# A change to a kernel

A Trainium2 kernel in raw Bass. Each change is traced through the code before it is run; then its result is given, and at the end why.

## The inputs

From the reference program:

~~~python
D_MODEL = 1024
BATCH = 1
SEQ = 512
DEPTH = 2
N_A_LAYERS = DEPTH // 2
N_B_LAYERS = DEPTH - N_A_LAYERS
MLSTM_HEADS = 8
MLSTM_QK_DIM = D_MODEL // 2 // MLSTM_HEADS
MLSTM_V_DIM = D_MODEL // MLSTM_HEADS
MLSTM_CHUNK = 64
MLSTM_SPLITS = [MLSTM_HEADS * MLSTM_QK_DIM, MLSTM_HEADS * MLSTM_QK_DIM, MLSTM_HEADS * MLSTM_V_DIM,
                MLSTM_HEADS * MLSTM_V_DIM, MLSTM_HEADS, MLSTM_HEADS]
MLSTM_IN = sum(MLSTM_SPLITS)
FOX_HEADS = 16
FOX_HEAD_DIM = D_MODEL // FOX_HEADS
FOX_BLOCK = 128
D_FF = 2816
CONV_WIDTH = 3
EPS = 1e-6
GRID_W = 64
CTX_LEN = 256
CHUNK = 128
A_GROUPS = 4
A_W = D_MODEL // 2
A_GROUP_DIM = A_W // A_GROUPS
B_HEAD_DIM = 64
B_W = D_MODEL // 2
B_HEADS = B_W // B_HEAD_DIM
WIN_H = 8
WIN_W = 16
MIX_IN = 2 * A_W + 3 * B_W
MIX_OUT = A_W + B_W
CONV_K = 31
CONV_W = D_MODEL
FFN = 4 * D_MODEL
N_EVEN = (DEPTH + 1) // 2
N_ODD = DEPTH // 2
NEG = -1e30
_drawn_inputs = setup_inputs
def setup_inputs(seed=0):
    out = dict(first_inputs(seed))
    for name, value in second_inputs(seed + 1).items():
        if name != "x":
            out[name + "_2"] = value
    return out
def setup_inputs(seed=0):
    import zlib
    import numpy as np
    out = dict(_drawn_inputs(seed))
    spreads = {}
    factors = {'ctx_2': 7.063,
     'c_ctx_2': 3.069,
     'norm_g_2': 3.366,
     'ln_v_g_2': 8.0,
     'b_sp_2': 7.914,
     'rpb_2': 64.0,
     'b_pw1_2': 35.934,
     'b_dw_2': 26.412,
     'ln_c_g_2': 41.724,
     'ln_c_b_2': 64.0,
     'b_pw2_2': 64.0}
    for name, (base, spread) in spreads.items():
        noise = np.random.default_rng([zlib.crc32(name.encode()), seed]).standard_normal(out[name].shape)
        drawn = base * np.exp(spread * noise) if base else spread * noise
        out[name] = __import__('jax').numpy.asarray(drawn.astype(out[name].dtype))
    for name, factor in factors.items():
        out[name] = (out[name] * factor).astype(out[name].dtype)
    return out
~~~

## The kernel

This version passes the check below. Parts that the changes do not touch are left out, as marked.

~~~python
from contextlib import ExitStack
import concourse.bass as bass
from concourse import mybir
ALU = mybir.AluOpType
ACT = mybir.ActivationFunctionType
AX = mybir.AxisListType
F32 = mybir.dt.float32
F32R = mybir.dt.float32r
P = 128
T = 512
TB = T // P
D = 1024
DT = D // P
CTX = 256
# ... lines 15 to 20 stand in the diff
FF2 = 4096
SLOTS = 4
KC = 4
GC = 256
CONV_K = 31
PAD = CONV_K // 2
# ... lines 27 to 45 left out
VBLOCKS = -(-VROWS // P)
# ... lines 47 to 61 left out
MIX_STAGES = ["m_q0", "m_k0", "m_v0", "m_o0", "m_v1", "m_o1", "m_q1", "m_k1", "m_v2", "m_o2", "m_v3", "m_o3"]
# ... lines 63 to 66 left out
MIX_PAIRS = 4
# ... lines 68 to 71 left out
def linear_plan():
# ... lines 73 to 90 left out
    for name, n, k in stages:
        plan[name] = dict(name=name, groups=n, ktiles=k, chunk=c, group=g)
# ... lines 93 to 95 left out
FILLS = ["pre0", "mlstm", "ffn0", "kv", "pre1", "fox", "ffn1", "ctx", "even", "mix", "mlp0", "odd", "conf", "mlp1"]
FILL = {name: 8 * i for i, name in enumerate(FILLS)}
# ... lines 98 to 108 left out
READY = {name: 8 * i for i, name in enumerate(f for f in FILLS if f not in ("mlstm", "fox", "mix", "conf", "ffn0", "ffn1", "kv", "pre0"))}
HIDDEN = {"f0": 0, "f1": 22, "s0": 44, "s1": 60}
def build(nc, a, out, consts):
    plan, chunks = linear_plan()
    with ExitStack() as ctx:
# ... lines 114 to 134 left out
        S = at("S", 188 * K, [P, 4, T])
# ... lines 136 to 147 left out
        ident = small("ident", [P, P])
# ... lines 149 to 184 left out
        o_tm = at("o_tm", 16 * K, [P, TB, D])
# ... lines 186 to 226 left out
        G = ctx.enter_context(nc.psum_tensor("G", [P, 4, 512], F32))
        M = ctx.enter_context(nc.psum_tensor("M", [P, 4, 512], F32))
# ... lines 229 to 235 left out
        h_lo = sem("h_lo")
# ... lines 237 to 290 left out
        ml = {k: sem(f"ml_{k}") for k in ("bc", "n1", "e", "s", "p", "num", "den", "ss", "z", "f", "y", "t")}
        fx = {k: sem(f"fx_{k}") for k in ("bc", "n0", "s", "m", "e", "p", "t", "pt", "o", "y")}
        na = {k: sem(f"na_{k}") for k in ("s", "m", "e", "p", "t", "pt", "o", "y")}
        (rp_dma, tb_t, tb_r, tb_b, sg_y, nv_t, nv_c, tb_e, ctx_dma, ct_t, ct_c, wsp_dma, sg_t, sg_w, sg_dg, sg_bc, sg_b, sg_v,
         sg_r, sg_n, sg_m, glu_a, cv_d, cv_s, cv_m, cv_t, cv_y, cv_w, cv_pe, cv_v, cv_a, cv_x, cv_h, fin_t, fin_m, fin_c) = [
            sem(k) for k in ("rp_dma tb_t tb_r tb_b sg_y nv_t nv_c tb_e ctx_dma ct_t ct_c wsp_dma sg_t sg_w sg_dg sg_bc sg_b "
                             "sg_v sg_r sg_n sg_m glu_a cv_d cv_s cv_m cv_t cv_y cv_w cv_pe cv_v cv_a cv_x cv_h fin_t fin_m "
                             "fin_c").split()]
# ... lines 299 to 306 left out
        def wait_read(eng, name, g):
            n = group_of(name, g)
            eng.wait_ge(pair_read[n % 2], n // 2 + 1)
        def wait_all_read(eng, name):
            last = plan[name]["groups"] - 1
            wait_read(eng, name, last - 1)
            wait_read(eng, name, last)
# ... lines 314 to 317 left out
        def keep_warm(pe, name):
            for _ in range(WARM.get(name, 0)):
                pe.matmul(M[:, 2, 0:GC], ident[:], VT[:, 0:GC], start=True, stop=True, skip_group_check=True)
        ident4 = ident[:].unsqueeze(1).to_broadcast([P, TB, P])
        def h_ready_wait(eng, name, t):
            eng.wait_ge(h_ready, READY[name] + t + 1)
        def fill_act(act, name, ready, shift, after, n=T, after_upper=None, tiles=range(DT)):
# ... lines 325 to 341 left out
        def fill_dve(dve, name, produce, shift, after, n=T, after_upper=None):
            def low(t):
                if t == KC and after_upper:
                    dve.wait_ge(chunk_used, after_upper)
                dve.wait_ge(h_hi, FILL[name] + t + 1)
# ... lines 347 to 351 left out
                ins.then_inc(h_lo, 1)
            if after:
                dve.wait_ge(chunk_used, after)
            for t in range(DT):
                if FILL[name] + t - 3 > 0:
                    dve.wait_ge(h_lo, FILL[name] + t - 3)
# ... lines 358 to 367 left out
        def squares_act(act, name, src, stage):
            st = plan[stage]
            first = 8 * NORM[name]
            def evacuate(i, p, g):
                if not in_last(stage, g):
                    wait_read(act, stage, g)
                for m in range(2):
# ... lines 375 to 377 left out
                    if in_last(stage, g):
                        if m == 0:
                            act.wait_ge(bank_sum, LAST_SUMS[stage])
                        elif name in PIPED:
# ... lines 382 to 384 left out
                    if name in PIPED and g == 3 and m:
                        act.activation(SQ[:, m, LEFT], src[:, g * 2 + m, LEFT], ACT.Square).then_inc(left_sq, 1)
                        wait_read(act, stage, g)
                        act.activation(SQ[:, m, RIGHT], src[:, g * 2 + m, RIGHT], ACT.Square).then_inc(n_sq, 1)
                        continue
                    act.activation((SQ if g else SA)[:, m:m + 1, :], src[:, ds(g * 2 + m, 1), :],
                                   ACT.Square).then_inc(n_sq, 1)
            return evacuate
        def squared_banks(act, stage, name, p, g):
            for m in range(2):
# ... lines 395 to 397 left out
                if m:
                    act.activation(SQ[:, m, LEFT], G[:, 2 * p + m, LEFT], ACT.Square).then_inc(left_sq, 1)
                    act.activation(SQ[:, m, RIGHT], G[:, 2 * p + m, RIGHT], ACT.Square).then_inc(n_sq, 1)
                else:
                    act.activation(SQ[:, m, :], G[:, 2 * p + m, :], ACT.Square).then_inc(n_sq, 1)
# ... lines 403 to 414 left out
        def norm_act(act, name, src, ready, blocks=TB, scale=1.0 / D):
            i, n = NORM[name], blocks * P
            for t in range(DT if src is not None else 0):
# ... lines 418 to 420 left out
                act.activation(SQ[:, t % 2, 0:n], src[:, t, 0:n], ACT.Square).then_inc(n_sq, 1)
# ... lines 422 to 435 left out
        def unscaled_act(act, name, source, weight, after):
            first = 8 * NORM[name]
            for t in range(DT):
                act.wait_ge(x_ready, RESIDS[source] + t + 1)
                act.wait_ge(n_ss, first + t - 1)
                act.activation(SQ[:, t % 2, :], X[:, t, :], ACT.Square).then_inc(n_sq, 1)
# ... lines 442 to 445 left out
        def stored_squares_act(act, name, source, weight, after, behind):
            for t in range(DT):
# ... lines 448 to 451 left out
                act.activation(squared[:, t, :], X[:, t, :], ACT.Square).then_inc(n_sq, 1)
# ... lines 453 to 458 left out
        def unscaled_dve(dve, name, weight, t):
            dve.wait_ge(h_hi, FILL[name] + t + 1)
            dve.scalar_tensor_tensor(H_lo[:, t, :], X[:, t, :], weight(t), H_hi[:, t, :], ALU.mult,
                                     ALU.subtract).then_inc(h_lo, 1)
# ... lines 463 to 469 left out
        def pre_dve(dve, name, src, gain, shift, after, blocks=TB):
# ... lines 471 to 499 left out
        def split_hi(act, chunk):
            j = chunk % SLOTS
            act.wait_ge(raw_landed[j], 32 * (chunk // SLOTS + 1))
            act.wait_ge(chunk_used, chunk + 1)
            act.activation(w_hi[:, j, :], raw[:, j, :], ACT.Copy).then_inc(hi_done, 1)
        def split_lo(dve, chunk):
# ... lines 506 to 517 stand in the diff
                    yield
                if evacuate:
                    if not last:
                        eng.wait_ge(chunk_used, 2 * n + 6 + (g == 0 and name in PAIRED_FIRST))
                    evacuate(g // 2, n % 2, g)
                    yield
        def in_last(name, g):
            return name in LAST_BANKS and g == plan[name]["groups"] - 1
        def last_bank_wait(eng, name, g, m):
            if m == 0:
                eng.wait_ge(bank_done, LAST_BANKS[name])
            else:
                eng.wait_ge(chunk_used, 2 * group_of(name, g) + 6)
        def held(eng, name, split):
            split(eng, 2 * group_of(name, plan[name]["groups"] - 1) + 5)
        def groups(eng, name, split, evacuate, spare=None):
            finish(group_steps(eng, name, split, evacuate, spare))
# ... lines 535 to 548 left out
        def ffn1_act(act, layer):
# ... lines 550 to 552 left out
            for part in range(3):
                def up(i, p, g):
# ... lines 555 to 568 left out
                    if layer == 1 and part == 2 and g < 4:
                        for t in (2 * g, 2 * g + 1):
                            act.wait_ge(ct_c, t + 1)
                            act.wait_ge(n_ss, 8 * NORM["ctx"] + t - 1)
                            act.activation(ct_sq[:, t % 2, :], ct[:, t, :], ACT.Square).then_inc(n_sq, 1)
                steps = group_steps(act, f"f{layer}_up{part}", split_hi, up)
# ... lines 575 to 579 left out
                if part == 2:
                    act.preload_act_table_set(LN_EXP)
# ... lines 582 to 587 left out
                groups(act, f"f{layer}_down{part}", split_hi,
                       (down, None, squares_act(act, f"fpost{layer}", Y, f"f{layer}_down2"))[part])
        def ffn1_dve(dve, link, layer, spare=None):
            base = HIDDEN[f"f{layer}"]
            cw = ROW["ffn_conv_w"] + 132 * layer
            for part in range(3):
# ... lines 594 to 620 left out
                groups(dve, f"f{layer}_up{part}", split_lo, up,
                       (lambda j: spare(j) if j == 0 else None) if spare and part else None)
# ... lines 623 to 647 left out
                groups(dve, f"f{layer}_down{part}", split_lo, down if part else None, spare)
# ... lines 649 to 687 left out
        def pool_mod(pool):
            pool.wait_ge(h_lo, FILL["pre0"] + 8)
# ... lines 690 to 702 left out
            pool.wait_ge(h_lo, FILL["even"] + 8)
# ... lines 704 to 724 left out
        def mod_columns(pe, layer):
            count = 3 if layer else 4
            pe.wait_ge(mod_e, 4 * layer + count)
            for r in range(count):
                for q in range(4):
                    first = 16 * r + q
                    mm = pe.matmul(M[:, 3, first:first + 13:4], mod_source(r)[:, q * P:q * P + P], ident[:, 0:P:32],
# ... lines 732 to 759 left out
        def mlstm_pe(pe, linear, linear_units, gate_rows, from_h, squares_behind):
            h0 = from_h("pre0")
            mode = {"q": "F", "k": "F", "v": "T", "o": "T"}
            def row_turns():
                pe.wait_ge(row_c, 2)
                for q, r in enumerate((4, 2)):
                    for b in range(TB):
                        mm = pe.transpose(M[:, 3, (q * TB + b) * 8:(q * TB + b) * 8 + 8],
                                          mrows[0:8, r, b * P:b * P + P], ident[0:8, 0:8])
                mm.then_inc(row_t, 1)
            def rows_of(q):
                if q:
                    pe.wait_ge(ml["p"], 8 * q)
                else:
                    pe.wait_ge(log_c, 1)
                for e in range(2):
                    h = 2 * q + e
                    pe.matmul(M[:, e, :], sel_x[0:40, h:h + 1].to_broadcast([40, P]), m_row[:], start=True,
                              stop=True).then_inc(ml["bc"], 1)
            def scores(q, piece):
                if piece == 0:
                    wait_read(pe, f"m_q{q // 2}", 0)
                    wait_read(pe, f"m_k{q // 2}", 0)
                    pe.wait_ge(ml["e"], 8 * q + 7)
                else:
                    pe.wait_ge(ml["p"], 8 * q + (2, 6)[piece - 1])
                for s, col in (((0, 0),), ((1, 0), (3, 3 * P)), ((2, 0),))[piece]:
                    for e in range(2):
                        hs = slice(HP * e, HP * e + HP)
                        mm = pe.matmul(M[:, e, col:col + T - s * P], mK[hs, q, s * P:s * P + P], mQ[hs, q, s * P:T],
                                       start=(col == 0), stop=True, skip_group_check=True)
# ... lines 791 to 819 stand in the diff
                    next(units)
                    pe.wait_ge(setup_c, 2)
                    pe.wait_ge(n_sd, NORM["pre0"] + 1)
                    for b in range(TB):
                        mm = pe.transpose(M[:, 1, b:b + 1], log_row[0:1, b * P:b * P + P], ident[0:1, 0:1])
                    mm.then_inc(log_t, 1)
# ... lines 826 to 833 left out
            work = woven()
            for q in range(MIX_PAIRS):
                for slot, count in enumerate(WOVEN_UNITS[q]):
                    for _ in range(count):
                        next(work)
                    if slot < 3:
                        scores(q, slot)
                    if slot == 3:
                        if q < MIX_PAIRS - 1:
                            rows_of(q + 1)
                        else:
# ... lines 845 to 859 stand in the diff
                g = int(name[3])
                if name[2] == "q":
                    def out(i, p, _):
                        act.activation(two(mQ, g), G[:, 2 * p:2 * p + 2, :], ACT.Copy,
                                       scale=0.125).then_inc(pair_read[p], 1)
                elif name[2] == "k":
                    def out(i, p, _):
                        act.activation(two(mK, g), G[:, 2 * p:2 * p + 2, :], ACT.Copy).then_inc(pair_read[p], 1)
                elif name[2] == "v":
# ... lines 869 to 876 left out
                        one.then_inc(pair_read[p], 1)
                else:
                    def out(i, p, _):
                        for b in range(TB):
                            one = act.activation(o_tm[:, b, g * GC:g * GC + GC], tokens_out(p)[:, b], ACT.Sigmoid,
                                                 scale=token_root[:, b:b + 1])
# ... lines 883 to 889 stand in the diff
            act.wait_ge(log_t, 1)
            act.activation(log_T[:], M[:, 1, 0:TB], ACT.Copy).then_inc(log_c, 1)
            act.wait_ge(log_c, 1)
            act.activation(token_root[:], log_T[:], ACT.Exp, scale=-0.5).then_inc(log_c, 1)
            act.wait_ge(row_d, 1)
            act.activation(mrows[0:8, 2, :], mrows[0:8, 2, :], ACT.Exp).then_inc(row_a, 1)
# ... lines 896 to 902 left out
            def decays(h):
                act.wait_ge(ml["bc"], h + 1)
                act.wait_ge(ml["n1"], h + 1)
                for s in range(TB):
# ... lines 907 to 909 left out
                        one = act.activation(part[:, P:T - s * P], M[:, h % 2, (s + 1) * P:T], ACT.Exp, bias=bias,
                                             scale=-1.0)
                    one.then_inc(ml["e"], 1)
            def squares(h):
                act.wait_ge(ml["num"], h + 1)
# ... lines 915 to 921 stand in the diff
                act.wait_ge(ml["z"], h + 1)
                act.activation(n3[:, h, :], n2[:, h, :], ACT.Ln, scale=1.0 / P).then_inc(ml["f"], 1)
                act.wait_ge(ml["f"], 2 * h + 1)
                act.activation(n3[:, h, :], n3[:, h, :], ACT.Exp, scale=-0.5).then_inc(ml["f"], 1)
            def woven():
                for name in MIX_WOVEN:
                    yield from evacuations(name)
            act.preload_act_table_set(LN_EXP)
# ... lines 930 to 932 left out
            work, taken = woven(), 0
            def follow(q, slot):
                nonlocal taken
                for _ in range(woven_steps(q, slot, 3) - taken):
                    next(work)
# ... lines 938 to 943 stand in the diff
                    factor(h)
# ... lines 945 to 956 stand in the diff
                act.wait_ge(ml["t"], t + 1)
                act.activation(H_hi[:, t, :], turned(t), ACT.Copy, scale=vt("mlstm_norm", t)).then_inc(h_hi, 1)
        def low_turned(dve, tiles):
            for t in tiles:
                dve.wait_ge(h_hi, FILL["mlstm"] + t + 1)
# ... lines 962 to 968 stand in the diff
            dve.wait_ge(n_row, NORM["pre0"] + 1)
            dve.tensor_tensor(mrows[0:8, 1, :], M[32:40, 2, :], root[32:40, :], ALU.mult)
            link(dve.tensor_tensor(mrows[0:8, 5, :], M[96:104, 2, :], root[96:104, :], ALU.mult))
            link(dve.scalar_tensor_tensor(mrows[0:8, 1, :], mrows[0:8, 1, :], b_m[:, 1:2], mrows[0:8, 5, :], ALU.add,
                                          ALU.add))
# ... lines 974 to 984 left out
            keys = lows("m_k0")
# ... lines 986 to 993 left out
            dve.tensor_copy(sel_x[0:32, :], ident[0:32, 0:16])
            dve.tensor_copy(sel_x[32:48, :], ident[32:48, 32:48])
# ... lines 996 to 1001 left out
            finish(lows("m_v0"))
# ... lines 1003 to 1008 left out
            finish(lows("m_o0"))
            finish(lows("m_v1"))
            def masked(h):
                dve.wait_ge(ml["bc"], h + 1)
                if h >= 2:
                    dve.wait_ge(ml["ss"], h - 1)
# ... lines 1015 to 1018 left out
                one.then_inc(ml["n1"], 1)
            masked(0)
            masked(1)
            finish(lows("m_o1"))
            def weighted(h, s, piece, col):
                q, e = h // 2, h % 2
                dve.wait_ge(ml["s"], 3 * q + piece)
                dve.wait_ge(ml["e"], 8 * q + 4 * e + s + 1)
                part = m_part(h, s)
# ... lines 1028 to 1038 stand in the diff
                dve.scalar_tensor_tensor(n2[:, h, :], n1[:, h, :], EPS * P, stat[:, h, 0:4], ALU.mult,
                                         ALU.add).then_inc(ml["z"], 1)
            def output(h):
                dve.wait_ge(ml["f"], 2 * h + 2)
# ... lines 1043 to 1049 stand in the diff
                for name in MIX_WOVEN:
                    yield from lows(name)
            work, taken = woven(), 0
            def follow(q, slot):
                nonlocal taken
                for _ in range(woven_steps(q, slot, 2) - taken):
                    next(work)
                    taken += 1
            for q in range(MIX_PAIRS):
                for piece, parts in ((1, ((0, 0),)), (2, ((1, 0), (3, 3 * P))), (3, ((2, 0),))):
                    for e in range(2):
# ... lines 1061 to 1078 stand in the diff
        WOVEN_STEPS = (8 * 7 - FOX_AHEAD) // 2
        xl_at = [0, P, 3 * P, 6 * P]
        def units_by(step):
            return min(FOX_AHEAD + 2 * (step + 1), 8 * 7)
        def evacuated_by(step, each):
            done = units_by(step) if step >= 0 else FOX_AHEAD
# ... lines 1085 to 1098 left out
        def fox_pe(pe, linear, linear_units, from_h, squares_behind):
            def scores(n):
# ... lines 1101 to 1105 left out
                elif n > FOX_TWICE:
                    pe.wait_ge(fx["m"], 2 * n - 2)
                elif n:
# ... lines 1109 to 1114 left out
            def turn(n, e):
                b = n % TB
                if 2 * n + e:
                    pe.wait_ge(fx["pt"], 2 * n + e)
                pe.wait_ge(fx["p"], 2 * n + e + 1)
                for s in range(b + 1):
                    place = s if e == 0 else b - s
                    mm = pe.transpose(M[:, 2, place * P:place * P + P], probs(e, b)[:, s * P:s * P + P], ident[:])
                mm.then_inc(fx["t"], 1)
# ... lines 1124 to 1134 left out
            def row(h):
                if h == 0:
                    pe.wait_ge(row_c, 5)
                elif h // 2 >= 3:
# ... lines 1139 to 1150 left out
            work = woven()
            next(work)
            next(work)
            wait_all_read(pe, "kv_k")
            scores(0)
            next(work)
            next(work)
            outs = linear_units("x_out", H_hi, H_lo, need=from_h("fox"), behind=squares_behind("post1"), every=1)
            def unit(n):
                if n < WOVEN_STEPS:
                    next(work)
            for n in range(FOX_STEPS):
                q, b = n // TB, n % TB
                if n == WOVEN_STEPS:
                    finish(work)
# ... lines 1166 to 1168 left out
                if n >= 2:
                    turn(n - 2, 0)
# ... lines 1171 to 1173 left out
                if n >= 2:
                    turn(n - 2, 1)
# ... lines 1176 to 1180 left out
            for n in (FOX_STEPS - 2, FOX_STEPS - 1):
                for e in range(2):
                    turn(n, e)
# ... lines 1184 to 1187 left out
        def fox_act(act):
# ... lines 1189 to 1191 left out
            def evacuations(name):
# ... lines 1193 to 1203 left out
                return group_steps(act, name, split_hi, out)
            act.wait_ge(mod_s, 1)
            keys = group_steps(act, "kv_k", split_hi, None)
# ... lines 1207 to 1231 left out
            def turned(n, e):
                q, b = n // TB, n % TB
                if b == 0 and q:
                    act.wait_ge(fx["o"], q)
                act.wait_ge(fx["t"], 2 * n + e + 1)
                act.activation(turned_probs(e, b), M[:, 2, 0:(b + 1) * P].rearrange("p (s n) -> p s n", n=P),
                               ACT.Copy).then_inc(fx["pt"], 1)
# ... lines 1239 to 1244 left out
            act.preload_act_table_set(EXP_TANH)
# ... lines 1246 to 1251 left out
            work, taken = woven(), 0
            for n in range(FOX_STEPS):
                q, b = n // TB, n % TB
                exps(n, 0)
                if n >= 2:
                    turned(n - 2, 0)
                exps(n, 1)
                if n >= 2:
                    turned(n - 2, 1)
                if b < 2 and q < FOX_PAIRS - 1:
                    row(2 * (q + 1) + b)
                for _ in range(evacuated_by(n - 1, 3) - taken):
                    next(work)
                    taken += 1
                if n == WOVEN_STEPS:
                    finish(work)
# ... lines 1268 to 1270 left out
            for e in range(2):
                turned(FOX_STEPS - 2, e)
            mixed(6)
            for e in range(2):
                turned(FOX_STEPS - 1, e)
            mixed(7)
            act.preload_act_table_set(LN_EXP)
        def fox_dve(dve, link):
            def produce(t):
                if t >= KC:
                    dve.wait_ge(h_lo, FILL["pre1"] + t - 3)
                dve.scalar_tensor_tensor(S[:, t % 4, :], X[:, t, :], vt("norm_mix_pre", 8 + t), root, ALU.mult,
                                         ALU.mult).then_inc(h_ready, 1)
            def low(t):
                dve.wait_ge(h_hi, FILL["pre1"] + t + 1)
                dve.tensor_tensor(H_lo[:, t, :], S[:, t % 4, :], H_hi[:, t, :], ALU.subtract).then_inc(h_lo, 1)
# ... lines 1287 to 1289 left out
            lows = group_steps(dve, "kv_k", split_lo, keys_out)
# ... lines 1291 to 1299 left out
            next(lows)
            next(lows)
            next(lows)
# ... lines 1303 to 1307 left out
            next(lows)
            next(lows)
            next(lows)
# ... lines 1311 to 1313 left out
            next(lows)
            next(lows)
            next(lows)
# ... lines 1317 to 1321 left out
            next(lows)
            for t in range(KC, DT):
                low(t)
            finish(lows)
# ... lines 1326 to 1356 left out
            def mixed(t):
                dve.wait_ge(h_hi, FILL["fox"] + t + 1)
                dve.tensor_tensor(H_lo[:, t, :], Y[:, t, :], H_hi[:, t, :], ALU.subtract).then_inc(h_lo, 1)
            masked(0)
            finish(group_steps(dve, "x_q0", split_lo, None))
            masked(1)
            def woven():
                for name in FOX_STAGES[1:]:
                    yield from group_steps(dve, name, split_lo, None)
            work, taken = woven(), 0
            for n in range(FOX_STEPS):
# ... lines 1368 to 1378 left out
                for _ in range(evacuated_by(n - 2, 2) - taken):
                    next(work)
                    taken += 1
                if n == WOVEN_STEPS + 1:
                    finish(work)
# ... lines 1384 to 1415 left out
        def bias_rows_pe(pe):
            pe.wait_ge(rp_dma, 64)
            pe.transpose(M[:, 2, 0:120], rp[:], ident[0:120, 0:120]).then_inc(tb_t, 1)
# ... lines 1419 to 1442 left out
        def gating_turns(pe):
            pe.wait_ge(wsp_dma, 16)
            for g in range(4):
                mm = pe.transpose(M[:, 2, g * P:g * P + P], S[:, 0, g * P:g * P + P], ident[:])
# ... lines 1447 to 1501 left out
        def near_pe(pe, linear, linear_units, from_h, squares_behind):
            even = from_h("even")
            def scores(n):
# ... lines 1505 to 1510 left out
                elif n > NEAR_TWICE:
                    pe.wait_ge(na["m"], 2 * n - 2)
                elif n:
# ... lines 1514 to 1524 left out
            def turn(n, e):
                b = n % TB
                if 2 * n + e:
                    pe.wait_ge(na["pt"], 2 * n + e)
                pe.wait_ge(na["p"], 2 * n + e + 1)
                for s in range(4):
                    col = (s + 2 * (b == 0)) % 4 * P
                    mm = pe.transpose(M[:, 2, s * P:s * P + P], nL[e][b][:, col:col + P], ident[:])
                mm.then_inc(na["t"], 1)
# ... lines 1534 to 1558 left out
            for g in range(2):
                wait_read(pe, "n_v", g)
                for b in range(TB):
                    for m in range(2):
                        col = GC * (b % 2) + P * m
                        mm = pe.transpose(M[:, 2 * g + b // 2, col:col + P], nVF[:, 2 * g + m, b * P:b * P + P], ident[:])
# ... lines 1565 to 1573 left out
            work = woven()
            next(work)
# ... lines 1576 to 1578 left out
            next(work)
            outs = linear_units("n_out", H_hi, H_lo, need=from_h("mix"), behind=squares_behind("mlp0"), every=1)
            for n in range(NEAR_STEPS):
                q, b = n // TB, n % TB
                if n == 6:
                    finish(work)
                if NEAR_UNITS[n]:
                    next(work)
                if b == 2 and q:
                    values(q - 1)
                if n >= 2:
                    turn(n - 2, 0)
                for _ in range(NEAR_UNITS[n] - 1):
                    next(work)
                if n in (10, 11, 13, 15):
                    next(outs)
                if n >= 2:
                    turn(n - 2, 1)
# ... lines 1597 to 1599 left out
            for n in (NEAR_STEPS - 2, NEAR_STEPS - 1):
                for e in range(2):
                    turn(n, e)
# ... lines 1603 to 1606 left out
        def near_act(act):
            def evacuations(name):
# ... lines 1609 to 1620 left out
                return group_steps(act, name, split_hi, out)
# ... lines 1622 to 1634 left out
            def turned(n, e):
                q, b = n // TB, n % TB
                if b == 0 and q:
                    act.wait_ge(na["o"], q)
                act.wait_ge(na["t"], 2 * n + e + 1)
                act.activation(nPT[e][:, :, b * P:b * P + P], M[:, 2, :].rearrange("p (s n) -> p s n", n=P),
                               ACT.Copy).then_inc(na["pt"], 1)
# ... lines 1642 to 1649 left out
            act.preload_act_table_set(LN_EXP)
# ... lines 1651 to 1654 left out
            groups(act, "n_v", split_hi, values_out)
# ... lines 1656 to 1669 left out
            work, taken = woven(), 0
            for n in range(NEAR_STEPS):
                exps(n, 0)
                if n >= 2:
                    turned(n - 2, 0)
                exps(n, 1)
                if n >= 2:
                    turned(n - 2, 1)
                for _ in range(near_by(n - 1, 3) - taken):
                    next(work)
                    taken += 1
                if n == 8:
                    finish(work)
# ... lines 1683 to 1685 left out
            for e in range(2):
                turned(NEAR_STEPS - 2, e)
            mixed(6)
            for e in range(2):
                turned(NEAR_STEPS - 1, e)
            mixed(7)
        def near_dve(dve, link):
            gating_stats(dve, link)
            groups(dve, "n_v", split_lo, None)
            gating_centred(dve, link)
            finish(group_steps(dve, "n_q0", split_lo, None))
# ... lines 1697 to 1701 left out
            finish(group_steps(dve, "n_k0", split_lo, None))
# ... lines 1703 to 1725 left out
            def mixed(t):
                dve.wait_ge(h_hi, FILL["mix"] + t + 1)
                dve.tensor_tensor(H_lo[:, t, :], Y[:, t, :], H_hi[:, t, :], ALU.subtract).then_inc(h_lo, 1)
            def woven():
                for name in ("n_q1", "n_k1"):
                    yield from group_steps(dve, name, split_lo, None)
            work, taken = woven(), 0
            for n in range(NEAR_STEPS):
# ... lines 1734 to 1741 left out
                for _ in range(near_by(n - 2, 2) - taken):
                    next(work)
                    taken += 1
                if n == 8:
                    finish(work)
# ... lines 1747 to 1753 left out
        def add_to_x(dve, link, name, mod, first, behind=None, spare=None, norm=None):
            def evacuate(i, p, g):
# ... lines 1756 to 1777 left out
            groups(dve, name, split_lo, evacuate, spare)
        def ffn2_act(act, layer, then):
            for part in range(4):
# ... lines 1781 to 1786 left out
                groups(act, f"s{layer}_up{part}", split_hi, up)
                if part == 3:
                    act.preload_act_table_set(LN_EXP)
                    if layer == 0:
                        mod_rows(act, 1, range(3))
                groups(act, f"s{layer}_down{part}", split_hi,
                       squares_act(act, then, X, f"s{layer}_down3") if part == 3 else None)
        def ffn2_dve(dve, link, layer):
            modulation = modulation_steps(dve, link, 1) if layer == 0 else iter(())
            def spare(j):
                next(modulation, None)
            for part in range(4):
# ... lines 1799 to 1804 left out
                groups(dve, f"s{layer}_up{part}", split_lo, up, spare)
# ... lines 1806 to 1808 left out
                add_to_x(dve, link, f"s{layer}_down{part}", mods[layer], 40,
                         f"s{layer}_down{part - 1}" if part else ("n_out", "p_2")[layer], spare,
# ... lines 1811 to 1893 left out
        def second_act(act):
# ... lines 1895 to 1900 left out
            def squared(t):
# ... lines 1902 to 1904 left out
                act.activation(even_sq[:, t % 2, :] if t else even_sum[:], X[:, t, :], ACT.Square).then_inc(n_sq, 1)
# ... lines 1906 to 1933 left out
            for r in range(COPIES):
                act.activation(quarter_ident[quarter(r), :], ident[quarter(r), quarter(r)], ACT.Copy).then_inc(cv_h, 1)
# ... lines 1936 to 1974 left out
            last = group_of("p_1", DT - 1)
            act.wait_ge(chunk_used, 2 * last + 6)
# ... lines 1977 to 1980 left out
            for t in range(DT):
                act.wait_ge(cv_m, t + 1)
                act.activation(conf_squared[:, t, :], Y[:, t, :], ACT.Square).then_inc(n_sq, 1)
# ... lines 1984 to 2006 left out
        def plain(act, name, dst, src=None, func=ACT.Copy, scale=1.0, then=None):
            def evacuate(i, p, g):
# ... lines 2009 to 2016 left out
        def second_dve(dve, link):
            lows = group_steps(dve, "c_v", split_lo, None)
# ... lines 2019 to 2077 left out
            last = group_of("p_1", DT - 1)
            dve.wait_ge(chunk_used, 2 * last + 6)
# ... lines 2080 to 2093 left out
            def low(t):
                dve.wait_ge(h_hi, FILL["conf"] + t + 1)
                dve.tensor_tensor(H_lo[:, t, :], Y[:, t, :], H_hi[:, t, :], ALU.subtract).then_inc(h_lo, 1)
# ... lines 2097 to 2120 left out
        def vector_loads(eng, found, landed):
            for name, n, r, m in found:
                names = " ".join("abcd"[:len(a[name].shape)])
                flat = a[name].rearrange(f"{names} -> ({names})").rearrange("(r p) -> r p", p=P)
                eng.dma_start(v_rows[r % P:r % P + m, r // P, :], flat[n:n + m, :]).then_inc(landed, 16)
# ... lines 2126 to 2128 left out
        def _(sp):
# ... lines 2130 to 2142 left out
            def load_stage(name, source):
                st = plan[name]
                if name in PAIRED_FIRST:
                    for n in range(4):
                        chunk = 2 * group_of(name, 0) + n
                        k1 = min(KC, st["ktiles"] - KC * (n // 2))
                        sp.wait_ge(lo_done, chunk + 1)
                        load_chunk(source(n % 2)[:, KC * (n // 2):KC * (n // 2) + k1], chunk % SLOTS, k1)
                for g in range(2 if name in PAIRED_FIRST else 0, st["groups"]):
                    src = source(g)
                    for j in range(2):
                        chunk = 2 * group_of(name, g) + j
                        k1 = min(KC, st["ktiles"] - KC * j)
                        sp.wait_ge(lo_done, chunk + 1)
# ... lines 2157 to 2217 left out
        def _(pe):
# ... lines 2219 to 2222 left out
            def first_two(name, hi, lo, need, order, between=None, mode="F"):
                base, tiles = 2 * group_of(name, 0), plan[name]["ktiles"]
                waited = set()
                for g, t in order:
# ... lines 2227 to 2229 left out
                    chunk = base + 2 * (t // KC) + g
                    c, p = chunk % SLOTS, group_of(name, g) % 2
                    if t % KC == 0:
                        pe.wait_ge(lo_done, chunk + 5)
# ... lines 2234 to 2318 left out
            def from_h(fill):
                return lambda t: pe.wait_ge(h_lo, FILL[fill] + t + 1)
# ... lines 2321 to 2375 left out
            def pre_need(t):
# ... lines 2377 to 2382 left out
                pe.wait_ge(h_lo, FILL["pre0"] + t + 1)
            pe.wait_ge(i_dma, 16)
            pe.wait_ge(v0_dma, 16 * len(FIRST_VECTORS))
            pe.transpose(G[:, 0, 0:FIRST_ROWS], v_rows[0:FIRST_ROWS, 0, :],
                         ident[0:FIRST_ROWS, 0:FIRST_ROWS]).then_inc(setup_t, 1)
# ... lines 2388 to 2403 left out
            for r in list(range(1, VBLOCKS)) + [0]:
                bank, col = 1 + 2 * ((r - 1) % VBLOCKS // 4), (r - 1) % VBLOCKS % 4 * P
# ... lines 2406 to 2465 left out
        def _(act):
            vector_loads(act, FIRST_VECTORS, v0_dma)
            act.dma_start(ident[:], consts["ident"]).then_inc(i_dma, 16)
# ... lines 2469 to 2473 left out
            for t in range(DT):
# ... lines 2475 to 2480 left out
                act.activation(SQ[:, t % 2, :] if t else SA[:, 0, :], X[:, t, :], ACT.Square).then_inc(n_sq, 1)
# ... lines 2482 to 2532 left out
        def _(dve):
# ... lines 2534 to 2557 left out
            def spare(j):
# ... lines 2559 to 2598 left out
            lows = group_steps(dve, "c_k", split_lo, None)
# ... lines 2600 to 2608 left out
def finish(steps):
    for _ in steps:
        pass
class Chain:
    def __init__(self, engine, semaphore):
        self.engine, self.semaphore, self.n = engine, semaphore, 0
# ... lines 2615 to 2660 left out
~~~

## The check

Each version is built for the chip and then run in the instruction-level simulator with its race detector on. The run must end, and the outputs must be finite and agree with the reference within bounds. A version can fail by a data race, a semaphore race, a deadlock, NaN or inf, wrong values, a read of memory that it has not written, or a refusal by the build. The simulator fills memory that was never written with NaN and refuses most reads of bytes that still belong to an earlier tile.

## Change 1, to the kernel above

~~~diff
--- before.py
+++ after.py
@@ -15,6 +15,7 @@
 EPS = 1e-6
 LN_EXP = "natural_log_exp_and_others"
 EXP_TANH = "exp_and_others"
+SIGMOID = "sigmoid_and_others"
 NEG = -1e30
 FF1 = 2816
 FF1_T = FF1 // P
@@ -506,12 +507,12 @@
             j = chunk % SLOTS
             dve.wait_ge(hi_done, chunk + 1)
             dve.tensor_tensor(w_lo[:, j, :], raw[:, j, :], w_hi[:, j, :], ALU.subtract).then_inc(lo_done, 1)
-        def group_steps(eng, name, split, evacuate, spare=None):
+        def group_steps(eng, name, split, evacuate, spare=None, late=False):
             for g in range(plan[name]["groups"]):
                 n = group_of(name, g)
                 last = name in LAST_BANKS and g == plan[name]["groups"] - 1
                 for chunk in (2 * n + 4, 2 * n + 5):
-                    if chunk < chunks and not (last and chunk % 2):
+                    if chunk < chunks and not ((last or late) and chunk % 2):
                         split(eng, chunk)
                     if spare:
                         spare(chunk % 2)
@@ -791,29 +792,21 @@
                 mm.then_inc(ml["s"], 1)
             def values(h):
                 pe.wait_ge(ml["p"], 8 * (h // 2) + 7 + h % 2)
-                if h:
+                if 0 < h < 2 * MIX_PAIRS - 1:
                     pe.wait_ge(ml["y"], h)
                 wait_read(pe, f"m_v{h // 2}", 0)
                 for b in range(TB):
                     for s in range(b + 1):
-                        mm = pe.matmul(M[:, 2 + b // 2, (b % 2) * (P + 1):(b % 2 + 1) * (P + 1)],
+                        mm = pe.matmul(M[:, value_bank(h) + b // 2, (b % 2) * (P + 1):(b % 2 + 1) * (P + 1)],
                                        m_part(h, s)[:, (b - s) * P:(b - s) * P + P], mV[:, s, h, :],
                                        start=(b % 2 == 0 and s == 0), stop=(b % 2 == 1 and s == b),
                                        skip_group_check=True)
                 mm.then_inc(ml["num"], 1)
-            def turn(t, bank):
+            def turn(t):
                 pe.wait_ge(ml["y"], t + 1)
                 for b in range(TB):
-                    mm = pe.transpose(bank[:, b * P:b * P + P], o_tm[:, b, t * P:t * P + P], ident[:])
+                    mm = pe.transpose(turned(t)[:, b * P:b * P + P], o_tm[:, b, t * P:t * P + P], ident[:])
                 mm.then_inc(ml["t"], 1)
-            def early_turns(first):
-                for t in (first, first + 1):
-                    if t < 4:
-                        wait_read(pe, f"m_o{3 - t // 2 % 2}", 0)
-                        wait_read(pe, f"m_v3", 0)
-                    else:
-                        pe.wait_ge(h_lo, FILL["mlstm"] + t - 3)
-                    turn(t, G[:, t % 4, :])
             for name in MIX_FIRST[1:]:
                 units = linear_units(name, H_hi, H_lo, mode[name[2]], need=h0)
                 if name == "m_k0":
@@ -845,15 +838,24 @@
                             finish(work)
                         values(2 * q)
                         if q == MIX_PAIRS - 1:
-                            early_turns(0)
-                            early_turns(2)
-                            early_turns(4)
+                            wait_read(pe, "m_v3", 0)
+                            turn(0)
+                            turn(1)
                     if slot == 4:
                         values(2 * q + 1)
+            wait_read(pe, "m_o3", 0)
+            turn(2)
+            turn(3)
             def out_need(t):
-                if t in (2, 5):
-                    turn(6 + (t == 5), M[:, int(t == 5), :])
-                pe.wait_ge(h_lo, FILL["mlstm"] + (6 if t < 6 else t + 1))
+                if t == 1:
+                    pe.wait_ge(ml["y"], 7)
+                    turn(4)
+                    turn(5)
+                if t == 4:
+                    pe.wait_ge(ml["y"], 8)
+                    turn(6)
+                    turn(7)
+                pe.wait_ge(h_lo, FILL["mlstm"] + max(t, 1) + 1)
             linear("m_out", H_hi, H_lo, need=out_need, behind=squares_behind("post0"))
         def mlstm_act(act):
             def evacuations(name):
@@ -883,7 +885,7 @@
                         one.then_inc(pair_read[p], 1)
                         if g:
                             act.preload_act_table_set(LN_EXP)
-                return group_steps(act, name, split_hi, out)
+                return group_steps(act, name, split_hi, out, late=name == "m_o3")
             finish(evacuations("m_q0"))
             keys = evacuations("m_k0")
             next(keys)
@@ -915,7 +917,7 @@
                 act.wait_ge(ml["den"], h + 1)
                 for b in range(TB):
                     one = act.activation(m_part(h, 0)[:, b * P:b * P + P],
-                                         M[:, 2 + b // 2, (b % 2) * (P + 1):(b % 2) * (P + 1) + P], ACT.Square,
+                                         M[:, value_bank(h) + b // 2, (b % 2) * (P + 1):(b % 2) * (P + 1) + P], ACT.Square,
                                          accum_out=stat[:, h, b:b + 1])
                 one.then_inc(ml["ss"], 1)
             def factor(h):
@@ -938,6 +940,9 @@
                     taken += 1
             for q in range(MIX_PAIRS):
                 follow(q, 2)
+                if q == MIX_PAIRS - 1:
+                    act.preload_act_table_set(SIGMOID)
+                    finish(work)
                 for e in range(2):
                     h = 2 * q + e
                     squares(h)
@@ -945,12 +950,13 @@
                     if q < MIX_PAIRS - 1:
                         decays(h + 2)
                         follow(q, 3 + e)
-                    elif e == 0:
-                        finish(work)
-                        fill_turned(act, range(0, 6))
-            fill_turned(act, range(6, 8))
+                    else:
+                        fill_turned(act, range(4 * e, 4 * e + 4))
+            held(act, "m_o3", split_hi)
+        def value_bank(h):
+            return 0 if h == 2 * MIX_PAIRS - 1 else 2
         def turned(t):
-            return G[:, t % 4, :] if t < 6 else M[:, t - 6, :]
+            return (G[:, 0], G[:, 1], G[:, 2], G[:, 3], M[:, 2], M[:, 3], M[:, 0], M[:, 1])[t]
         def fill_turned(act, tiles):
             for t in tiles:
                 act.wait_ge(chunk_used, used_after("m_o3"))
@@ -962,7 +968,7 @@
                 dve.scalar_tensor_tensor(H_lo[:, t, :], turned(t), vt("mlstm_norm", t), H_hi[:, t, :], ALU.mult,
                                          ALU.subtract).then_inc(h_lo, 1)
         def mlstm_dve(dve, link, spare):
-            lows = lambda name: group_steps(dve, name, split_lo, None, None if name == "m_q0" else spare)
+            lows = lambda name: group_steps(dve, name, split_lo, None, None if name == "m_q0" else spare, name == "m_o3")
             finish(lows("m_q0"))
             dve.wait_ge(c_dma, 64)
             dve.wait_ge(g_mm, 1)
@@ -1028,11 +1034,12 @@
                 dve.tensor_tensor(part, M[:, e, col:col + T - s * P], part, ALU.mult).then_inc(ml["p"], 1)
             def denominators(h):
                 dve.wait_ge(ml["num"], h + 1)
-                den = M[:, 2:4, P:2 * P + 2:P + 1]
+                den = M[:, value_bank(h):value_bank(h) + 2, P:2 * P + 2:P + 1]
                 d2 = n1[:, h, :].rearrange("p (a b) -> p a b", a=2)
                 least = gates_T[:, 1, :, h].rearrange("p (a b) -> p a b", a=2)
                 link(dve.scalar_tensor_tensor(d2, den, -1.0, least, ALU.mult, ALU.max))
                 dve.tensor_tensor(d2, den, d2, ALU.max).then_inc(ml["den"], 1)
+            def spread(h):
                 dve.wait_ge(ml["den"], h + 1)
                 link(dve.tensor_tensor(n1[:, h, :], n1[:, h, :], n1[:, h, :], ALU.mult))
                 dve.wait_ge(ml["ss"], h + 1)
@@ -1043,7 +1050,7 @@
                 wait_read(dve, f"m_o{h // 2}", 0)
                 for b in range(TB):
                     y = o_tm[:, b, h * P:h * P + P]
-                    one = dve.scalar_tensor_tensor(y, M[:, 2 + b // 2, (b % 2) * (P + 1):(b % 2) * (P + 1) + P],
+                    one = dve.scalar_tensor_tensor(y, M[:, value_bank(h) + b // 2, (b % 2) * (P + 1):(b % 2) * (P + 1) + P],
                                                    n3[:, h, b:b + 1], y, ALU.mult, ALU.mult)
                 one.then_inc(ml["y"], 1)
             def woven():
@@ -1061,18 +1068,23 @@
                         for s, col in parts:
                             weighted(2 * q + e, s, piece, col)
                     follow(q, piece - 1)
+                if q == MIX_PAIRS - 1:
+                    finish(work)
                 for e in range(2):
                     h = 2 * q + e
                     denominators(h)
+                    if q == MIX_PAIRS - 1 and e == 1:
+                        low_turned(dve, range(2, 4))
+                    spread(h)
                     if q < MIX_PAIRS - 1:
                         masked(h + 2)
                     output(h)
                     if q < MIX_PAIRS - 1:
                         follow(q, 3 + e)
                     elif e == 0:
-                        finish(work)
-                        low_turned(dve, range(0, 6))
-            low_turned(dve, range(6, 8))
+                        low_turned(dve, range(0, 2))
+            low_turned(dve, range(4, 8))
+            held(dve, "m_o3", split_lo)
         FOX_AHEAD = 4
         FOX_PAIRS = FOX_HEADS // 2
         FOX_STEPS = TB * FOX_PAIRS
~~~

### Trace

1. The hunks, in order.
 - `SIGMOID` names a table set.
 - `group_steps` gains `late`, which skips the odd chunk's split.
 - `values(h)` waits on `ml["y"]` only for 0 < h < 7 and writes `M[:, value_bank(h) + b // 2]`.
 - `turn(t)` writes `turned(t)`; `early_turns` goes.
 - Turns 0 and 1 are issued before `values(7)`, 2 and 3 after it, 4 and 5 at `out_need(1)`, 6 and 7 at `out_need(4)`.
 - `out_need` waits on `h_lo` per tile.
 - ACT uses `late` for `m_o3`, preloads `SIGMOID`, finishes its woven work before `squares(6)`, fills tiles 0-3 and then 4-7, and calls `held`.
 - `value_bank` is new. `turned` maps tiles to G0-G3, M2, M3, M0, M1.
 - DVE splits `denominators` from `spread`, finishes work earlier, lowers tiles 0-1, 2-3 and 4-7, and calls `held`.

2. Split counts. `MIX_STAGES` has twelve stages, read as one group each by `wait_read(..., 0)`. If they begin at group 0, `m_v3` is n=10, `m_o3` is n=11 and `m_out` starts at n=12. The start of the plan is left out. `m_o3` would split chunks 26 and 27; `late` skips 27. `held` gives `2 * group_of(name, last) + 5` = 27, so exactly the skipped chunk is split, by both engines, before chunk 28 from `m_out`'s own steps. `late` does not remove a `yield`, so the `follow` counts keep their meaning. `spare` still runs.

3. Does delaying chunk 27 make a cycle? ACT reaches `held` after tiles 4-7, which need `ml["t"]` 8, so PE must pass `out_need(4)`. Chunk 27 belongs to `m_out` group 1. Unpaired, PE needs it only after all of group 0. Paired, `load_stage` puts group 0's upper half in chunk 26 and group 1's in 27, so `out_need(4)` at group 0's t=4 comes first. Chunk 26 is split inside the `m_o3` steps. `split_lo(27)` waits on `hi_done` 28, and ACT's `held` needs nothing from DVE beyond its earlier work. No cycle.

4. Head 7 in M0 and M1. Who last used them? The q=3 scores went to `M[:, e, ...]` and `weighted` reads them. One q gives 2 + 4 + 2 = 8 increments of `ml["p"]`, so four give 32. `values(7)` waits on `8 * 3 + 7 + 1` = 32, every weighted read. The decay and mask reads of those banks precede the scores through `ml["e"]` and `ml["n1"]`. `rows_of` is not called at q=3. Dropping the `ml["y"]` 7 wait is therefore harmless: head 6 sits in M2 and M3. Each bank gets its own `start` at b even, s=0, and 258 columns fit in 512. By the Trainium skill's PSUM page, a starting matmul clears bits only in its own bank and quadrants, so head 6 keeps its sums.

5. The readers of head 7. `squares`, `denominators` and `output` all use `value_bank(h)`; the denominator slice for h=7 is `M[:, 0:2, 128:258:129]`, columns 128 and 257 as before. `squares(7)` waits on `ml["den"]` 8, after DVE's denominator reads, and `output(7)` waits on `ml["f"]` 16, after ACT's. So ACT and DVE do not meet in M0 or M1. Between `denominators(7)` and `spread(7)`, `low_turned(2..3)` touches G2, G3 and `H_lo`, not `n1`; `spread` still waits on `ml["den"]`.

6. Turn writes.
 - 0 and 1 go to G0 and G1 after `wait_read(pe, "m_v3", 0)`. With n=10 the pair is 0, so that matches.
 - 2 and 3 go to G2 and G3 after `wait_read(pe, "m_o3", 0)`, pair 1.
 - 4 and 5 go to M2 and M3 after `ml["y"]` 7; `output(6)` has read them, and ACT's `squares(6)` is ordered through `ml["ss"]` before it.
 - 6 and 7 go to M0 and M1 after `ml["y"]` 8.
 Their inputs `o_tm` need y >= t+1, waited in `turn`. `ml["t"]` rises in order 0..7.

7. Can `m_out` overwrite a turned tile? Its group 0 writes G0 and G1. `out_need(0)` waits on `FILL["mlstm"] + max(0, 1) + 1`, two lows, and each low follows ACT's read through `h_hi`. Group 1 writes G2 and G3, whose tiles 2 and 3 are released at `h_lo` +4, waited at t=3. If the pair interleaved t by t, group 1's t=0 would race. The order passed to `first_two`, and whether `m_out` is paired, is left out. Paired, the load order and the `2 * n + 6 + (g == 0 and name in PAIRED_FIRST)` wait would give group 0 chunks 24 and 26, loaded as KC tiles of group 0, then KC of group 1. That is consistent with t=3 coming before group 1 starts. In the plain order it certainly does.

8. Waits at the tail, by hand. PE: `finish(work)`, `values(6)`, m_v3 read, turns 0 and 1, `values(7)`, m_o3 read, turns 2 and 3, `out_need(0)`. ACT: finish, `squares(6)`, `factor(6)`, tiles 0-3, `squares(7)`, `factor(7)`, tiles 4-7, `held`. DVE: finish, `denominators(6)`, `spread(6)`, `output(6)`, lows 0-1, `denominators(7)`, lows 2-3, `spread(7)`, `output(7)`, lows 4-7, `held`.
 ACT's tile 3 needs turn 3, which needs only `values(7)` and ACT's own earlier evacuation. `squares(7)` needs DVE past lows 0-1, already filled. `spread(7)` follows lows 2-3, also filled before `squares(7)`. PE at t=1 needs y 7; at t=4 it needs y 8, reached without anything PE has yet to do. Tile 4's `h_lo` is waited after turns 6 and 7. It closes.

9. Earlier `finish(work)` on ACT and DVE. ACT needs PE's `m_o3` units, which PE has issued by its own `finish(work)` before `values(6)`. PE needs lows 22 and 23, split in group 9's steps, and `m_o2`'s evacuation, earlier in ACT's order. From ACT, DVE needs at most `hi_done`, and ACT at that point waits on PE alone. No circle.

10. Table sets. Sigmoid needs its own set; the `m_o3` evacuation ends with `preload_act_table_set(LN_EXP)` before `factor(6)` uses Ln and Exp. Square is used between them. The Trainium skill's ScalarE page says a function absent from the active set gives wrong results, but that the back end inserts needed loads.

11. Tiles and names. `H_hi` is overwritten only after `chunk_used` reaches `used_after("m_o3")`, as before. `turned` and `value_bank` are in the scope of `build` and are called from later blocks; the local `turned` of `fox_act` and `near_act` does not shadow them here. `G[:, 0]` followed by a column slice gives [P, P].

12. Later writers of M2 and M3. Among them, `keep_warm` writes bank 2, and `mod_columns` bank 3. Sums behind `m_out` need its evacuated squares, hence the last tile, hence `h_lo` +8. The call sites of the other two are left out.

13. Weighing. No fault is shown. The riskiest new access is `m_out`'s write of G2 and G3 over turned tiles 2 and 3, closed by `pe.wait_ge(h_lo, FILL["mlstm"] + max(t, 1) + 1)` at t=3 unless the hidden order interleaves groups. Next is head 7 in M0 and M1, closed by the wait for `ml["p"]` 32. The forecast is that the version should pass, with the remaining risk a PSUM race.

Verdict before the run: it passes the check (chance of passing: 83 in 100).

### Result

The version passed the check. It also gave the right result on a Trainium2 chip.

## Why change 1 passed

A near version failed with a data race:

~~~text
PsumBankConflict: PSUM bank conflict (core 0): PE WRITE(G) and the earlier Activation READ(G) both use PSUM bank 2, partitions 0-31, and nothing orders them: the earlier instruction is Activation instruction #184 and engine PE is only synchronized with Activation instructions through #182.
Prior Instruction I-15183 : ACT Activation out=[dt.float32@o_tm_104_set+1792:[[4096, 128], [1, 256]]] in=[dt.float32@G_set+1280:[[2048, 128], [1, 256]], 0, dt.float32@token_root_74_set+1:[[4, 128], [1, 1]], 0] func=ActivationFunctionType.Sigmoid 
[cut]
~~~

From that version to this one:

~~~diff
--- before.py
+++ after.py
@@ -957,5 +957,5 @@
             return 0 if h == 2 * MIX_PAIRS - 1 else 2
         def turned(t):
-            return (G[:, 2], G[:, 3], G[:, 0], G[:, 1], M[:, 2], M[:, 3], M[:, 0], M[:, 1])[t]
+            return (G[:, 0], G[:, 1], G[:, 2], G[:, 3], M[:, 2], M[:, 3], M[:, 0], M[:, 1])[t]
         def fill_turned(act, tiles):
             for t in tiles:
~~~

Turns 0 and 1 are now issued between `values(6)` and `values(7)`, behind only `wait_read(pe, "m_v3", 0)` and each turn's `ml["y"]` wait. `m_v3` and `m_o3` are entries 10 and 11 of `MIX_STAGES`, so they use different pairs of G banks. With `turned` mapping tiles 0 and 1 to `G[:, 0]` and `G[:, 1]`, the `m_v3` wait covers the last readers. Tiles 2 and 3 go to the `m_o3` pair only after `wait_read(pe, "m_o3", 0)`.

The near version differs only in that tuple: tiles 0 and 1 went to `G[:, 2]` and `G[:, 3]`. Its message names a Sigmoid read at `G_set+1280`, which is bank 2, column 256. The output offset 1792 in `o_tm` is block 1, column 768, so g is 3: the `m_o3` evacuation. PE was synchronized with Activation only through #182, and the read is #184. The PE write is cut from the message, but it is likely turn 0.

The rule, in the message and the Trainium skill's PSUM page, is that two engines' accesses to one bank and quadrant must be ordered. This version passed in the simulator and was right on the chip; the near version on a chip is not run.

Another moved access, head 7 in M0 and M1, is held by `pe.wait_ge(ml["p"], 8 * (h // 2) + 7 + h % 2)`, which is 32, all weighted reads.

The trace in hindsight. The forecast was right. Step 6 decided it: it paired turns 0 and 1 with `m_v3`, and turns 2 and 3 with `m_o3`. 

Step 13 ranked `m_out`'s overwrite of tiles 2 and 3 as riskiest, while the near version broke at the earlier turn writes. Step 2 rested on an unprinted start of the plan; the message's Sigmoid read in bank 2 confirms that `m_o3` uses the second pair. Step 7 left the `first_two` order open and step 12 the call sites of the other M writers. The pass settles both for the simulator, and the right result on the chip agrees. Step 4's recount holds: 2 + 4 + 2 = 8 per q, 32 over four.

To carry over. When PE writes are moved ahead of another stage's evacuation, match each destination PSUM bank with the stage that last used it, and check that the wait before the write covers that stage's last readers.
